# A change to a kernel

A Trainium2 kernel in raw Bass. Each change is traced through the code before it is run; then its result is given, and at the end why.

## The inputs

From the reference program:

~~~python
D_MODEL = 1024
BATCH = 1
SEQ = 256
DEPTH = 1
DEC_BATCH = 1
DEC_SEQ = 1024
PAST_LEN = 128
HEAD_DIM = 64
MIX_WIDTH = D_MODEL
ATTN_WIDTH = MIX_WIDTH // 2
GMLP_WIDTH = MIX_WIDTH - ATTN_WIDTH
N_ATTN_HEADS = ATTN_WIDTH // HEAD_DIM
N_GMLP_GROUPS = GMLP_WIDTH // HEAD_DIM
IN_PROJ_WIDTH = 3 * ATTN_WIDTH + 2 * GMLP_WIDTH
GMLP_CHUNK = 128
DILATED_BRANCHES = ((128, 1), (512, 4), (2048, 16))
ATTN_BLOCK = 64
N_REL_BUCKETS = 32
REL_MAX_DISTANCE = 1024
N_EXPERTS = 16
EC_CAPACITY_FACTOR = 2
D_FF_EXPERT = 2816
DEEPNORM_ALPHA = (2 * DEPTH) ** 0.25
DEEPNORM_BETA = (8 * DEPTH) ** -0.25
LN_EPS = 1e-5
kernel_name = 'hybrid_dilated_attn_gmlp_ec_moe_encoder'
_drawn_inputs = setup_inputs
def setup_inputs(seed: int = 0) -> dict:
    key = jax.random.key(seed)
    ks = jax.random.split(key, 20)
    f32 = jnp.float32
    nrm = lambda k, shape, s: jax.random.normal(k, shape, f32) * s
    return {
        'x_prompt': nrm(ks[0], (BATCH, SEQ, D_MODEL), 1.0),
        'x_sample': nrm(ks[1], (DEC_BATCH, DEC_SEQ, D_MODEL), 1.0),
        'rel_bias_table': nrm(ks[2], (N_REL_BUCKETS, N_ATTN_HEADS), 0.5),
        'w_in': nrm(ks[3], (DEPTH, D_MODEL, IN_PROJ_WIDTH), D_MODEL ** -0.5),
        'b_in': nrm(ks[4], (DEPTH, IN_PROJ_WIDTH), 0.02),
        'gmlp_ln_g': 1.0 + nrm(ks[5], (DEPTH, GMLP_WIDTH), 0.02),
        'gmlp_ln_b': nrm(ks[6], (DEPTH, GMLP_WIDTH), 0.02),
        'gmlp_w_s': nrm(ks[7], (DEPTH, N_GMLP_GROUPS, GMLP_CHUNK, GMLP_CHUNK), GMLP_CHUNK ** -0.5),
        'gmlp_b_s': 1.0 + nrm(ks[8], (DEPTH, N_GMLP_GROUPS, GMLP_CHUNK), 0.02),
        'w_out': nrm(ks[9], (DEPTH, MIX_WIDTH, D_MODEL), MIX_WIDTH ** -0.5 * DEEPNORM_BETA),
        'ln1_g': 1.0 + nrm(ks[10], (DEPTH, D_MODEL), 0.02),
        'ln1_b': nrm(ks[11], (DEPTH, D_MODEL), 0.02),
        'w_router': nrm(ks[12], (DEPTH, D_MODEL, N_EXPERTS), D_MODEL ** -0.5),
        'w_gate': nrm(ks[13], (DEPTH, N_EXPERTS, D_MODEL, D_FF_EXPERT), D_MODEL ** -0.5),
        'w_up': nrm(ks[14], (DEPTH, N_EXPERTS, D_MODEL, D_FF_EXPERT), D_MODEL ** -0.5),
        'w_down': nrm(ks[15], (DEPTH, N_EXPERTS, D_FF_EXPERT, D_MODEL), D_FF_EXPERT ** -0.5 * DEEPNORM_BETA),
        'ln2_g': 1.0 + nrm(ks[16], (DEPTH, D_MODEL), 0.02),
        'ln2_b': nrm(ks[17], (DEPTH, D_MODEL), 0.02),
    }
def setup_inputs(seed=0):
    import zlib
    import numpy as np
    out = dict(_drawn_inputs(seed))
    spreads = {}
    factors = {'b_in': 4.726,
     'gmlp_ln_g': 28.297,
     'gmlp_ln_b': 29.089,
     'gmlp_b_s': 32.613,
     'ln1_b': 2.676,
     'ln2_g': 8.137,
     'ln2_b': 8.21,
     'rel_bias_table': 5.874,
     'ln1_g': 2.688}
    for name, (base, spread) in spreads.items():
        noise = np.random.default_rng([zlib.crc32(name.encode()), seed]).standard_normal(out[name].shape)
        drawn = base * np.exp(spread * noise) if base else spread * noise
        out[name] = __import__('jax').numpy.asarray(drawn.astype(out[name].dtype))
    for name, factor in factors.items():
        out[name] = (out[name] * factor).astype(out[name].dtype)
    return out
~~~

## The kernel

This version passes the check below. Parts that the changes do not touch are left out, as marked.

~~~python
import math
from contextlib import ExitStack
import numpy as np
import concourse.bass as bass
from concourse import mybir
F32 = mybir.dt.float32
F32R = mybir.dt.float32r
U32 = mybir.dt.uint32
ALU = mybir.AluOpType
ACT = mybir.ActivationFunctionType
AX_X = mybir.AxisListType.X
P = 128
D = 1024
KT = D // P
L_PROMPT, L_SAMPLE = 256, 1024
TOKENS = L_PROMPT + L_SAMPLE
TILES = TOKENS // P
PT = L_PROMPT // P
HEADS, HD = 8, 64
# ... lines 20 to 29 left out
BIAS_W = L_SAMPLE - P + L_SAMPLE
# ... lines 31 to 60 left out
    half = N_BUCKETS // 2
# ... lines 62 to 71 left out
def build(nc, a, outs):
    out_prompt, out_sample = outs
    w_in, w_out = a["w_in"][0], a["w_out"][0]
# ... lines 75 to 80 left out
    with ExitStack() as ctx:
        def sem(name):
            return ctx.enter_context(nc.semaphore(name))
        psum = ctx.enter_context(nc.psum_tensor("banks", [P, 8, 512], F32))
        HI, LO = 0, 1
        def place(name, start, *shape, dt=F32):
            with ExitStack() as alone:
                if start:
                    alone.enter_context(nc.sbuf_tensor(name + "_below", [P, start], F32))
                return alone.enter_context(nc.sbuf_tensor(name, [P, *shape], dt))[(slice(None),) * (1 + len(shape))]
        x_parts = place("x_parts", 0, 2, KT, TOKENS, dt=F32R)
# ... lines 92 to 95 left out
        gmT = place("gmT", 32768, AW // P, TOKENS)
        v_rows = place("v_rows", 37888, TILES, AW)
# ... lines 98 to 100 left out
        qT_first = place("qT_first", 43008, 3, TOKENS)
# ... lines 102 to 105 left out
        kT = place("kT", 46848, 4, TOKENS)
        vn = place("vn", 46848, TILES, AW)
        rel_rows = place("rel_rows", 32768, REL)
        rel_bias = place("rel_table", 34816, REL)
# ... lines 110 to 123 stand in the diff
        ln1_g, ln1_b = ln1[:, 0, :], ln1[:, 1, :]
        wr = place("w_router", 27648, KT, 32)
# ... lines 126 to 133 stand in the diff
        x1 = place("x1", 12288, 2, D)
        x1T = place("x1T", 14336, 2, KT, P)
        aff_a = place("aff_rows", 18432, L_SAMPLE // 2)
# ... lines 137 to 188 left out
        s_wh, s_wl, s_xh = sem("win_high"), sem("win_low"), sem("x_high")
        s_oh, s_ol, s_ch = sem("wout_high"), sem("wout_low"), sem("catT_high")
        s_ident, s_table1 = sem("ident_ready"), sem("table_one")
        s_job = sem("job_done")
        s_free = {"act": sem("freed_by_act"), "dve": sem("freed_by_dve")}
        s_rel_out, s_relT = sem("rel_stored"), [sem(f"relT_in{i}") for i in range(2)]
# ... lines 195 to 198 left out
        s_bq = sem("bq_scaled")
# ... lines 200 to 205 stand in the diff
        s_dup = [[sem(f"parts_in{i}{j}") for j in range(2)] for i in range(2)]
        s_zero = sem("zero_rows")
        s_catTc, s_mix = sem("catT_copied"), sem("mix_done")
# ... lines 209 to 211 left out
        s_wr0, s_addup, s_lp, s_lpc = sem("router_zeros"), sem("sum_of_four_ready"), sem("logit_parts_done"), sem("logit_parts_copied")
# ... lines 213 to 229 left out
        jobs = []
        for t in range(TILES + AHEAD):
            if t < TILES:
                jobs += [("xT", (t, i), "dve") for i in range(2)]
            if t >= AHEAD:
                jobs += [("gv", (0, t - AHEAD), "dve")]
        jobs += [("rel", i, "dve") for i in range(4)]
        jobs += [("ws", i, "act") for i in range(2)]
# ... lines 238 to 250 stand in the diff
        for n, (_, _, eng) in enumerate(jobs):
            freed.append(1 + sum(e == eng for _, _, e in jobs[:n]))
        x_jobs = [n for n, j in enumerate(jobs) if j[0] == "xT"]
        rel_jobs = [n for n, j in enumerate(jobs) if j[0] == "rel"]
        unit_jobs = [1 + max(n for n, j in enumerate(jobs) if j[0] == name and
                             (j[1][0] // 2 == half if name in ("q", "k", "gu") else j[1][0] == half))
                     for name, half, _ in WUNITS]
        PAIRS = L_SAMPLE // P // 2
# ... lines 259 to 265 stand in the diff
        def short_no(h):
            return PER_HEAD * h + 2 * SHORT_ROUND + 2
        def short_scored_in(R):
            return 0 <= R < ROUNDS and R % PAIRS == SHORT_ROUND
# ... lines 270 to 275 left out
        for R in range(ROUNDS + 2):
            if R < ROUNDS:
                pair_uses += [("scores", tile_no(R, 0)), ("scores", tile_no(R, 1))]
            if short_scored_in(R - 2):
                pair_uses += [("turned", short_no((R - 2) // PAIRS))]
            if 1 <= R <= ROUNDS:
                pair_uses += [("turned", tile_no(R - 1, 0)), ("turned", tile_no(R - 1, 1))]
        bank_pair = {use: 2 * (n % 3) for n, use in enumerate(pair_uses)}
# ... lines 284 to 295 stand in the diff
                     [(what, c) for what, c in (("k", 0), ("q", 0))]
        REST_OF_PIECE = [{"k": 9, "q": 10}, {"k": 4, "q": 8}]
        PARTS_IN = (3 * 16, 5 * 16)
# ... lines 299 to 306 stand in the diff
            return (i + PT) % TILES
        def pair(e, c):
            first = (7 * e + c) % 3 * 2
# ... lines 310 to 316 left out
        block = ctx.enter_context(nc.Block())
# ... lines 318 to 328 left out
        def _(sp):
# ... lines 330 to 349 left out
            for i in range(2):
                for e in range(AW // P):
                    sp.dma_start(bsT[HD * i:HD * i + HD, e, :],
                                 a["gmlp_b_s"][0, 2 * e + i:2 * e + i + 1, :].to_broadcast([HD, P])).then_inc(s_bs, 16)
            load_win(2)
            sp.wait_ge(s_free["dve"], freed[rel_jobs[-1]])
# ... lines 356 to 369 stand in the diff
            sp.wait_ge(s_wr0, 1)
            sp.dma_start(wr[:, :, 0:EXPERTS], a["w_router"][0].rearrange("(k p) e -> p k e", p=P)).then_inc(s_ln1, 16)
            def load_x(t):
                if t >= 2:
                    sp.wait_ge(s_res, t - 1)
                sp.dma_start(x_again[:, t % 2], token_rows(a["x_prompt"], a["x_sample"], tile_at(t))).then_inc(s_xa[t % 2], 16)
# ... lines 376 to 403 stand in the diff
                if t + 2 < TILES:
# ... lines 405 to 430 left out
        def _(pe):
# ... lines 432 to 434 left out
            def job(name):
                n = jn[0]
                assert jobs[n][0] == name
                if n >= 8:
                    eng, c = jobs[n - 8][2], freed[n - 8]
                    if c > waited[eng]:
                        pe.wait_ge(s_free[eng], c)
                        waited[eng] = c
                jn[0] += 1
                return psum[:, n % 8, :], jobs[n][1]
            def three_parts(out, w_of, x_of, first, last_one):
                for n, (wp, xp) in enumerate(((HI, HI), (HI, LO), (LO, HI))):
                    last = nc.tensor.matmul(out, w_of(wp), x_of(xp), start=first and n == 0, stop=last_one and n == 2)
                return last
# ... lines 449 to 481 left out
            for u, (name, half, _) in enumerate(WUNITS):
                if u == 0:
                    continue
                if (name, half) == ("v", 0):
                    pe.wait_ge(s_free["act"], freed[rel_jobs[-1] + 2])
                    for t in range(TILES):
                        bank, _ = job("gm")
                        pe.wait_ge(s_vn, t + 1)
                        for g in range(8):
                            last = nc.tensor.matmul(bank[HD * (g % 2):HD * (g % 2) + HD, g // 2 * P:(g // 2 + 1) * P],
                                                    vn[:, t, g * HD:(g + 1) * HD], wsT[:, g // 4, g % 4, :], start=True, stop=True)
                        last.then_inc(s_job, 1)
# ... lines 494 to 511 stand in the diff
                    pe.wait_ge(s_scored if what == "scores" else s_ptc, n + 1)
                return bank_pair[use]
            def parts_ready(h, piece):
                if h == 0:
                    pe.wait_ge(s_sh[piece], 3 + piece)
                    pe.wait_ge(s_sl[piece], 2 + piece)
                else:
                    pe.wait_ge(s_dup[h % 2][piece], PARTS_IN[piece] * ((h + 1) // 2))
            def scores(R):
                h, r = divmod(R, PAIRS)
                if r == 0:
                    parts_ready(h, 1)
# ... lines 524 to 533 stand in the diff
                        pe.wait_ge(s_zero, h + 1)
# ... lines 535 to 550 stand in the diff
                pe.wait_ge(s_soft, n + 1)
                b = pair_free(("turned", n))
                for k in range(blocks):
                    last = nc.tensor.transpose(psum[:, b + k // 4, k % 4 * P:(k % 4 + 1) * P], probs[n % 4][:, k * P:(k + 1) * P], ident)
                last.then_inc(s_pt, 1)
            def values(R):
# ... lines 557 to 614 stand in the diff
                    for g in range(4):
# ... lines 616 to 755 left out
        def _(act):
            act.dma_start(rowb, a["b_in"][0:1, 4 * AW:5 * AW].to_broadcast([P, AW])).then_inc(s_rowb, 16)
            act.dma_start(table[0:N_BUCKETS, :], a["rel_bias_table"]).then_inc(s_rel_in, 16)
            def split_win(u):
                act.wait_ge(s_win[u % 2], 16 * (u // 2 + 1))
# ... lines 761 to 766 stand in the diff
                if name == "xT":
                    t, i = arg
                    act.wait_ge(s_job, n + 1)
# ... lines 770 to 797 left out
                else:
                    et, c = arg
                    c0, cn = CH[c]
                    if name == "k" and arg == (0, 0):
                        nc.scalar.mul(b_qk[:, 0:4], b_qk[:, 0:4], -(HD ** -0.5)).then_inc(s_bq, 1)
                    if name == "q" and arg == (0, 0):
                        act.wait_ge(s_bq, 1)
                    dst = (q_tile(et) if name == "q" else kT[:, et, :])[:, c0:c0 + cn]
# ... lines 806 to 829 stand in the diff
                    act.wait_ge(s_pv, group_of[n - 4] + 1)
                b = bank_pair["turned", n]
                src = psum[:, b:b + 2, :].rearrange("p b (k c) -> p (b k) c", c=P)[:, 0:blocks, :]
                nc.scalar.copy(probsT[n % 4][:, 0:blocks, :], src).then_inc(s_ptc, 1)
            def exponent(n):
                act.wait_ge(s_scored, n + 1)
                if n >= 4:
                    act.wait_ge(s_pt, n - 3)
                col = n % 4 * 2
                nc.scalar.activation(probs[n % 4][:, :], scored[:, n % 2, :], ACT.Exp, bias=nmx[:, col:col + 1],
                                     scale=-1.0, accum_out=den[:, col:col + 1]).then_inc(s_probs, 1)
            def short_exponents(h):
                n = short_no(h)
                act.wait_ge(s_scored, n + 1)
                if n >= 4:
                    act.wait_ge(s_pt, n - 3)
                for j in range(PT):
                    col, cols = n % 4 * 2 + j, slice(j * L_PROMPT, (j + 1) * L_PROMPT)
# ... lines 848 to 883 stand in the diff
                    act.wait_ge(s_lp, m + 1)
                    if m >= 1:
                        act.wait_ge(s_log, m)
                    nc.scalar.copy(lpart, psum[:, 1, 0:P]).then_inc(s_lpc, 1)
# ... lines 888 to 989 left out
        def _(dve):
# ... lines 991 to 1006 left out
            def low(out, whole, high):
                return nc.vector.tensor_tensor(out, whole, high.bitcast(F32), ALU.subtract)
# ... lines 1009 to 1013 left out
            for n, (name, arg, eng) in enumerate(jobs):
# ... lines 1015 to 1050 left out
                elif name == "gm":
# ... lines 1052 to 1055 left out
                    tokens = slice(arg * P, (arg + 1) * P)
                    link(nc.vector.tensor_tensor(g, bank, bsT.rearrange("p e q -> p (e q)"), ALU.add))
                    done(nc.vector.tensor_tensor(gmT[:, :, tokens], gmT[:, :, tokens], g.rearrange("p (e q) -> p e q", q=P), ALU.mult))
                elif name == "v":
                    half, t = arg
                    if arg == (0, 0):
                        dve.wait_ge(s_const, 48)
                    cols = slice(half * W_COLS, (half + 1) * W_COLS)
# ... lines 1064 to 1080 stand in the diff
                n = tile_no(R, i)
                dve.wait_ge(s_qk, scores_done(R))
                if n >= 2:
                    dve.wait_ge(s_probs, n - 1)
                if r == 0 and i == 0:
                    dve.wait_ge(s_relT[h % 2], 16 * (h // 2 + 1))
                b = bank_pair["scores", n]
                biased(h, 2 * r + i, psum[:, b:b + 2, :].rearrange("p b c -> p (b c)"), n, slice(0, L_SAMPLE), n % 4 * 2).then_inc(s_scored, 1)
# ... lines 1089 to 1096 left out
            def normalise_probs(n, parts):
                width = (L_SAMPLE, L_PROMPT)[parts - 1]
                dve.wait_ge(s_probs, n + 1)
                if n >= 2:
                    dve.wait_ge(s_soft, n - 1)
                r = rden[:, n % 2 * 2:n % 2 * 2 + parts]
                link(nc.vector.reciprocal(r, den[:, n % 4 * 2:n % 4 * 2 + parts]))
                for j in range(parts):
# ... lines 1105 to 1146 stand in the diff
                r = resid[:, t % 2]
# ... lines 1148 to 1176 left out
            def soft_norm(t):
# ... lines 1178 to 1180 left out
                dve.wait_ge(s_aff, t) if t else dve.wait_ge(s_att, 2 * len(value_groups))
                link(nc.vector.reciprocal(rden[:, 0:1], ssum[:, t % 2:t % 2 + 1]))
                nc.vector.tensor_scalar(aff[:, t % 2, 0:EXPERTS], aff_e[:, t % 2], rden[:, 0:1], None, ALU.mult).then_inc(s_aff, 1)
            def aff_copy(t):
                dve.wait_ge(s_affT, t + 1)
# ... lines 1186 to 1201 stand in the diff
            link(nc.vector.memset(aff_a[0:80, :], -1.0))
# ... lines 1203 to 1338 left out
            for g in range(4):
                on = slice(32 * g, 32 * g + 32)
                ins = nc.vector.scalar_tensor_tensor(xs_p[0:CAP_P, g * QUARTER:(g + 1) * QUARTER], psum[on, short_bank(EXPERTS - 1, NC), 0:QUARTER],
# ... lines 1342 to 1346 left out
            for half in range(2):
                c = slice(512 * half, 512 * half + 512)
                ins = nc.vector.scalar_tensor_tensor(xs[:, c], psum[:, pair(EXPERTS - 1, NC)[half], :], gates[:, 0, EXPERTS - 1:EXPERTS], xs[:, c],
# ... lines 1350 to 1354 left out
        def _(pool):
# ... lines 1356 to 1374 left out
            def take_high_away(h, step):
                what, c0 = REST_STEPS[step]
# ... lines 1377 to 1383 stand in the diff
                    take_high_away(h, step)
# ... lines 1385 to 1457 left out
~~~

## The check

Each version is built for the chip and then run in the instruction-level simulator with its race detector on. The run must end, and the outputs must be finite and agree with the reference within bounds. A version can fail by a data race, a semaphore race, a deadlock, NaN or inf, wrong values, a read of memory that it has not written, or a refusal by the build. The simulator fills memory that was never written with NaN and refuses most reads of bytes that still belong to an earlier tile.

## Change 1, to the kernel above

~~~diff
--- before.py
+++ after.py
@@ -110,14 +110,14 @@
         gln_g, gln_b = gln[:, 0, :], gln[:, 1, :]
         def q_tile(et):
             return qT_first[:, et, :] if et < 3 else qT_last[:, 0, :]
-        relT = place("relT", 0, 2, BIAS_W)
-        scored = place("scored", 3840, 2, L_SAMPLE)
-        probs = [place(f"probs{i}", at, L_SAMPLE) for i, at in enumerate((5888, 6912, 7936, 30976))]
-        probsT = [place(f"probsT{i}", at, KT, P) for i, at in enumerate((8960, 9984, 29952, 18688))]
-        q_parts = place("q_parts", 11008, 2, TOKENS, dt=F32R)
-        k_high = place("k_high", 13568, 2, TOKENS, dt=F32R)
-        k_low = place("k_low", 16128, 2, TOKENS, dt=F32R)
-        q_again = [place(f"q_again{i}", at, P * TILES // 2, dt=F32R) for i, at in enumerate((19712, 32000))]
+        relT = [place(f"relT{i}", at, BIAS_W) for i, at in enumerate((30720, 4352))]
+        scored = place("scored", 6272, 2, L_SAMPLE)
+        probs = [place(f"probs{i}", at, L_SAMPLE) for i, at in enumerate((8320, 9344, 10368, 11392))]
+        probsT = [place(f"probsT{i}", at, KT, P) for i, at in enumerate((12416, 13440, 14464, 15488))]
+        q_parts = [place(f"q_parts{i}", at, TOKENS, dt=F32R) for i, at in enumerate((0, 16512))]
+        k_high = [place(f"k_high{i}", at, TOKENS, dt=F32R) for i, at in enumerate((1280, 17792))]
+        k_low = [place(f"k_low{i}", at, TOKENS, dt=F32R) for i, at in enumerate((2560, 19072))]
+        q_again = [place(f"q_again{i}", at, L_SAMPLE // 2, dt=F32R) for i, at in enumerate((3840, 29952))]
         wout = place("wout_raw", 43008, KT, D)
         attT = place("attT", 20480, HEADS // 2, TOKENS)
         ln1 = place("ln1", 25600, 2, D)
@@ -126,8 +126,8 @@
         lpart = place("logit_parts", 27904, P)
         addup = place("sum_of_four", 28032, EXPERTS)
         x_again = place("x_again", 16384, 2, D)
-        wout_hi = place("wout_hi", 0, KT, D, dt=F32R)
-        wout_lo = place("wout_lo", 37888, KT, D, dt=F32R)
+        wout_front = place("wout_parts_front", 0, 8, D, dt=F32R)
+        wout_back = place("wout_parts_back", 37888, 8, D, dt=F32R)
         catT = place("catT_parts", 28672, 2, 2, KT, P, dt=F32R)
         ax1 = place("ax1", 8192, 2, D)
         resid = place("resid", 10240, 2, D)
@@ -200,6 +200,7 @@
         s_qk, s_scored, s_probs = sem("qk_done"), sem("scored"), sem("probs_ready")
         s_soft = sem("probs_normalised")
         s_pt, s_ptc, s_pv, s_att = sem("probsT_done"), sem("probsT_copied"), sem("pv_done"), sem("att_out")
+        s_wout_gm = sem("wout_gm_in")
         s_wout, s_ln1, s_xa = sem("wout_in"), sem("ln1_in"), [sem(f"x_again{i}") for i in range(2)]
         s_sh, s_sl = [sem(f"first_head_high{i}") for i in range(2)], [sem(f"first_head_low{i}") for i in range(2)]
         s_kq, s_rest = sem("qk_high"), sem("qk_rest")
@@ -238,13 +239,17 @@
         CH = [(0, 512), (512, 512), (1024, 256)]
         BLOCKS = [("gv", 4 * AW), ("gu", 3 * AW), ("v", 2 * AW), ("k", AW), ("q", 0)]
         WUNITS = [(name, half, c + half * W_COLS) for name, c in BLOCKS for half in range(AW // W_COLS)]
+        LAST_UNIT = WUNITS[-1][0:2]
         for name, half, _ in WUNITS:
             if (name, half) == ("v", 0):
                 jobs += [("gm", t, "dve") for t in range(TILES)]
             if (name, half) == ("gv", 0):
                 continue
             if name in ("q", "k", "gu"):
-                jobs += [(name, (2 * half + j, c), "act") for j in range(2) for c in range(3)]
+                if (name, half) == LAST_UNIT:
+                    jobs += [(name, (2 * half + j, c), "act") for c in range(3) for j in range(2)]
+                else:
+                    jobs += [(name, (2 * half + j, c), "act") for j in range(2) for c in range(3)]
             else:
                 jobs += [(name, (half, t), "dve") for t in range(TILES)]
         freed = []
@@ -259,7 +264,7 @@
         ROUNDS = HEADS * PAIRS
         PER_HEAD = 2 * PAIRS + 1
         SHORT_ROUND = 1
-        S_COL, S_TILE = L_PROMPT, PT
+        S_TILE = PT
         def tile_no(R, i):
             h, r = divmod(R, PAIRS)
             return PER_HEAD * h + 2 * r + i + (r > SHORT_ROUND)
@@ -284,12 +289,27 @@
         used_before = {use: pair_uses[n - 3] for n, use in enumerate(pair_uses) if n >= 3}
         value_groups = []
         for R in range(ROUNDS):
+            if R == ROUNDS - 2:
+                value_groups.append((short_no(HEADS - 1),))
             value_groups.append((tile_no(R, 0), tile_no(R, 1)))
-            if short_scored_in(R - 1):
+            if short_scored_in(R - 1) and R < ROUNDS - 2:
                 value_groups.append((short_no((R - 1) // PAIRS),))
         group_of = {n: g for g, tiles in enumerate(value_groups) for n in tiles}
         taken_out = [2 * g for g in range(len(value_groups))]
+        def value_bank(R):
+            return 7 if R == ROUNDS - 1 else 6
         PIECES = [(0, L_PROMPT), (L_PROMPT, L_SAMPLE)]
+        OF_PIECE = [slice(L_SAMPLE, TOKENS), slice(0, L_SAMPLE)]
+        def parts_col(token):
+            return (token - L_PROMPT) % TOKENS
+        W_ORDER = [4, 5, 6, 7, 0, 1, 2, 3]
+        W_HOME = {(HI, 4): (wout_front, 0), (HI, 5): (wout_front, 1), (LO, 4): (wout_front, 2), (LO, 5): (wout_front, 3),
+                  (HI, 6): (wout_front, 4), (HI, 7): (wout_front, 5), (HI, 0): (wout_front, 6), (HI, 1): (wout_front, 7),
+                  (LO, 6): (wout_back, 0), (LO, 7): (wout_back, 1), (LO, 0): (wout_back, 2), (LO, 1): (wout_back, 3),
+                  (HI, 2): (wout_back, 4), (LO, 2): (wout_back, 5), (HI, 3): (wout_back, 6), (LO, 3): (wout_back, 7)}
+        def w_out_part(part, k):
+            block, i = W_HOME[part, k]
+            return block[:, i, :]
         HIGH_STEPS = [(what, piece) for piece in (1, 0) for what in ("k", "q")]
         HIGH_AT = {0: (0,), 1: (1,), 2: (2, 3)}
         REST_STEPS = [(what, c) for what in ("k", "q") for c in range(L_PROMPT, TOKENS, L_PROMPT)] + \
@@ -299,8 +319,7 @@
         def halves(h):
             return slice(HD * (h % 2), HD * (h % 2) + HD), slice(HD - HD * (h % 2), 2 * HD - HD * (h % 2))
         def again_tiles(h):
-            first = S_TILE + (S_TILE + 1 - h % 2) % 2
-            return first // 2, slice(first, TILES, 2)
+            return slice(1 - h % 2, L_SAMPLE // P, 2)
         def by_tiles(t):
             return t.rearrange("p (t c) -> p t c", c=P)
         def tile_at(i):
@@ -356,14 +375,15 @@
             sp.dma_start(rel_d[:, :], rel_bias[0:HEADS, :]).then_inc(s_rel_out, 16)
             for n in range(3, len(WUNITS)):
                 load_win(n)
-            sp.wait_ge(s_job, len(jobs))
-            sp.wait_ge(s_rel_out, 16)
             def load_relT(h):
                 if h >= 2:
                     sp.wait_ge(s_scored, PER_HEAD * (h - 1))
                 src = bass.AP(tensor=rel_d.tensor, offset=h * REL, ap=[[1, P], [1, BIAS_W]])
-                sp.dma_start(relT[:, h % 2, :], src).then_inc(s_relT[h % 2], 16)
+                sp.dma_start(relT[h % 2], src).then_inc(s_relT[h % 2], 16)
+            sp.wait_ge(s_rel_out, 16)
+            sp.wait_ge(s_wl, len(WUNITS))
             load_relT(0)
+            sp.wait_ge(s_job, len(jobs))
             load_relT(1)
             for i, name in enumerate(("ln1_g", "ln1_b")):
                 sp.dma_start(ln1[:, i, :], a[name][0:1, :].to_broadcast([P, D])).then_inc(s_ln1, 16)
@@ -376,28 +396,34 @@
             def copy_parts(h, piece):
                 here, there = halves(h)
                 slot, (c0, cn) = h % 2, PIECES[piece]
-                cols, done = slice(c0, c0 + cn), s_dup[h % 2][piece]
+                tokens, cols, done = slice(c0, c0 + cn), OF_PIECE[piece], s_dup[h % 2][piece]
                 sp.wait_ge(s_kq, len(HIGH_STEPS) * (h - 1) + HIGH_STEPS.index(("k", piece)) + 1)
-                sp.dma_start(k_high[there, slot, cols].bitcast(F32), k_high[here, slot, cols].bitcast(F32)).then_inc(done, 16)
+                sp.dma_start(k_high[slot][there, cols].bitcast(F32), k_high[slot][here, cols].bitcast(F32)).then_inc(done, 16)
                 if piece == 1:
-                    first, tiles = again_tiles(h)
                     sp.wait_ge(s_kq, len(HIGH_STEPS) * (h - 1) + HIGH_STEPS.index(("q", piece)) + 1)
-                    sp.dma_start(by_tiles(q_again[slot][there, :].bitcast(F32))[:, first:first + PAIRS, :],
-                                 by_tiles(q_parts[here, slot, :].bitcast(F32))[:, tiles, :]).then_inc(done, 16)
+                    sp.dma_start(by_tiles(q_again[slot][there, :].bitcast(F32)),
+                                 by_tiles(q_parts[slot][here, cols].bitcast(F32))[:, again_tiles(h), :]).then_inc(done, 16)
                 sp.wait_ge(s_rest, len(REST_STEPS) * (h - 1) + REST_OF_PIECE[piece]["k"])
                 for half in (here, there)[0:1 + piece]:
-                    sp.dma_start(k_low[half, slot, cols].bitcast(F32), kT[here, h // 2, cols]).then_inc(done, 16)
+                    sp.dma_start(k_low[slot][half, cols].bitcast(F32), kT[here, h // 2, tokens]).then_inc(done, 16)
                 sp.wait_ge(s_rest, len(REST_STEPS) * (h - 1) + REST_OF_PIECE[piece]["q"])
-                sp.dma_start(q_parts[there, slot, cols].bitcast(F32), q_tile(h // 2)[here, cols]).then_inc(done, 16)
+                sp.dma_start(q_parts[slot][there, cols].bitcast(F32), q_tile(h // 2)[here, tokens]).then_inc(done, 16)
+            w_rows = w_out.rearrange("(k p) f -> p k f", p=P)
             for h in range(1, HEADS):
                 for piece in (1, 0):
                     copy_parts(h, piece)
                 if h + 1 < HEADS:
                     load_relT(h + 1)
+                if h == 4:
+                    for piece in range(2):
+                        sp.wait_ge(s_dup[0][piece], PARTS_IN[piece])
+                        sp.wait_ge(s_dup[1][piece], PARTS_IN[piece] * 2)
+                    sp.dma_start(wout[:, 4:6, :], w_rows[:, 4:6, :]).then_inc(s_wout_gm, 16)
             for piece in range(2):
                 sp.wait_ge(s_dup[1][piece], PARTS_IN[piece] * (HEADS // 2))
-            sp.dma_start(wout[:, :, :], w_out.rearrange("(k p) f -> p k f", p=P)).then_inc(s_wout, 16)
-            sp.wait_ge(s_qk, (PAIRS + 1) * HEADS)
+            sp.dma_start(wout[:, 6:8, :], w_rows[:, 6:8, :]).then_inc(s_wout, 16)
+            sp.dma_start(wout[:, 0:4, :], w_rows[:, 0:4, :]).then_inc(s_wout, 16)
+            sp.wait_ge(s_pv, len(value_groups))
             load_x(0)
             load_x(1)
             for t in range(TILES):
@@ -494,18 +520,19 @@
                 pe.wait_ge(s_wl, u + 1)
                 w = win_parts[:, :, u % 2]
                 if name in ("q", "k", "gu"):
-                    for j in range(2):
-                        for c0, cn in CH:
-                            bank, _ = job(name)
-                            for k in range(KT):
-                                last = three_parts(bank[:, 0:cn], lambda p: w[:, p, k, j * P:(j + 1) * P],
-                                                   lambda p: x_parts[:, p, k, c0:c0 + cn], k == 0, k == KT - 1)
-                            last.then_inc(s_job, 1)
+                    for _ in range(6):
+                        bank, (et, c) = job(name)
+                        j, (c0, cn) = et % 2, CH[c]
+                        for k in range(KT):
+                            last = three_parts(bank[:, 0:cn], lambda p: w[:, p, k, j * P:(j + 1) * P],
+                                               lambda p: x_parts[:, p, k, c0:c0 + cn], k == 0, k == KT - 1)
+                        last.then_inc(s_job, 1)
                 else:
                     for t in range(TILES):
                         rows_unit(name, w, t)
-            for eng in ("act", "dve"):
-                pe.wait_ge(s_free[eng], sum(e == eng for _, _, e in jobs))
+            freed_in_all = {eng: sum(e == eng for _, _, e in jobs) for eng in ("act", "dve")}
+            pe.wait_ge(s_free["act"], freed_in_all["act"] - 2)
+            pe.wait_ge(s_free["dve"], freed_in_all["dve"])
             def pair_free(use):
                 if use in used_before:
                     what, n = used_before[use]
@@ -524,10 +551,10 @@
                 first = [0, 0]
                 for i in range(2):
                     first[i] = pair_free(("scores", tile_no(R, i)))
-                    q0 = (S_TILE + 2 * r + i) * P
+                    q0 = (2 * r + i) * P
                     for c in range(2):
-                        nc.tensor.matmul(psum[:, first[i] + c, :], q_parts[:, h % 2, q0:q0 + P],
-                                         k_high[:, h % 2, S_COL + c * 512:S_COL + c * 512 + 512], start=True, stop=False)
+                        nc.tensor.matmul(psum[:, first[i] + c, :], q_parts[h % 2][:, q0:q0 + P],
+                                         k_high[h % 2][:, c * 512:c * 512 + 512], start=True, stop=False)
                 if r == SHORT_ROUND:
                     parts_ready(h, 0)
                     if h < 2:
@@ -535,16 +562,16 @@
                     if h:
                         pe.wait_ge(s_scored, short_no(h - 1) + 1)
                     for j in range(PT):
-                        out, q = psum[:, 7, j * L_PROMPT:(j + 1) * L_PROMPT], q_parts[:, h % 2, j * P:(j + 1) * P]
-                        nc.tensor.matmul(out, q, k_high[:, h % 2, 0:L_PROMPT], start=True, stop=False)
-                        last = nc.tensor.matmul(out, q, k_low[:, h % 2, 0:L_PROMPT], start=False, stop=True)
+                        q0 = parts_col(j * P)
+                        out, q = psum[:, 7, j * L_PROMPT:(j + 1) * L_PROMPT], q_parts[h % 2][:, q0:q0 + P]
+                        nc.tensor.matmul(out, q, k_high[h % 2][:, OF_PIECE[0]], start=True, stop=False)
+                        last = nc.tensor.matmul(out, q, k_low[h % 2][:, OF_PIECE[0]], start=False, stop=True)
                     last.then_inc(s_qk, 1)
                 for c in range(2):
                     for i in range(2):
-                        half, tile = slice(HD * i, HD * i + HD), S_TILE + 2 * r + i
-                        q = q_parts[half, h % 2, tile * P:(tile + 1) * P] if i == h % 2 else \
-                            q_again[h % 2][half, tile // 2 * P:(tile // 2 + 1) * P]
-                        last = nc.tensor.matmul(psum[:, first[i] + c, :], q, k_low[half, h % 2, S_COL + c * 512:S_COL + c * 512 + 512],
+                        half, tile = slice(HD * i, HD * i + HD), 2 * r + i
+                        q = q_parts[h % 2][half, tile * P:(tile + 1) * P] if i == h % 2 else q_again[h % 2][half, r * P:(r + 1) * P]
+                        last = nc.tensor.matmul(psum[:, first[i] + c, :], q, k_low[h % 2][half, c * 512:c * 512 + 512],
                                                 start=False, stop=True)
                 last.then_inc(s_qk, 1)
             def turn_probs(n, blocks):
@@ -557,58 +584,72 @@
                 h = R // PAIRS
                 tiles = tile_no(R, 0), tile_no(R, 1)
                 pe.wait_ge(s_ptc, tiles[1] + 1)
-                pe.wait_ge(s_att, taken_out[group_of[tiles[0]]])
+                bank = value_bank(R)
+                if bank == 6:
+                    pe.wait_ge(s_att, taken_out[group_of[tiles[0]]])
+                else:
+                    pe.wait_ge(s_scored, short_no(HEADS - 1) + 1)
                 for k in range(KT):
                     for i in range(2):
-                        last = nc.tensor.matmul(psum[HD * i:HD * i + HD, 6, 0:P], v_rows[:, S_TILE + k, h * HD:(h + 1) * HD],
+                        last = nc.tensor.matmul(psum[HD * i:HD * i + HD, bank, 0:P], v_rows[:, S_TILE + k, h * HD:(h + 1) * HD],
                                                 probsT[tiles[i] % 4][:, k, :], start=k == 0, stop=k == KT - 1)
                 last.then_inc(s_pv, 1)
             def short_values(h):
                 n = short_no(h)
                 pe.wait_ge(s_ptc, n + 1)
+                if h == HEADS - 1:
+                    pe.wait_ge(s_att, taken_out[group_of[n]])
                 for k in range(PT):
                     for j in range(PT):
                         last = nc.tensor.matmul(psum[HD * j:HD * j + HD, 6, P:2 * P], v_rows[:, k, h * HD:(h + 1) * HD],
                                                 probsT[n % 4][:, PT * j + k, :], start=k == 0, stop=k == PT - 1)
                 last.then_inc(s_pv, 1)
-            for R in range(ROUNDS + 2):
-                if R < ROUNDS:
-                    scores(R)
+            for R in range(ROUNDS):
+                scores(R)
+                if R == 0:
+                    pe.wait_ge(s_free["act"], freed_in_all["act"])
                 if R >= 2:
                     values(R - 2)
                 if short_scored_in(R - 3):
                     short_values((R - 3) // PAIRS)
                 if short_scored_in(R - 2):
                     turn_probs(short_no((R - 2) // PAIRS), PT * PT)
-                if 1 <= R <= ROUNDS:
+                if R >= 1:
                     turn_probs(tile_no(R - 1, 0), KT)
                     turn_probs(tile_no(R - 1, 1), KT)
-            pe.wait_ge(s_att, 2 * len(value_groups))
-            pe.wait_ge(s_ln1, 48)
-            pe.wait_ge(s_addup, 1)
+            short_values(HEADS - 1)
+            turn_probs(tile_no(ROUNDS - 1, 0), KT)
+            turn_probs(tile_no(ROUNDS - 1, 1), KT)
+            values(ROUNDS - 2)
+            values(ROUNDS - 1)
             def mix(t, j):
                 if j == 0:
                     pe.wait_ge(s_catTc, t + 1)
                     if t >= 2:
                         pe.wait_ge(s_res, t - 1)
-                for k in range(KT):
+                for n, k in enumerate(W_ORDER):
                     if t == 0 and j == 0:
-                        pe.wait_ge(s_ol, k + 1)
-                    if j == 0 and k == 2 and t >= 2:
+                        pe.wait_ge(s_ol, n + 1)
+                    if j == 0 and n == 2 and t >= 2:
                         logits(t - 2)
-                    if j == 1 and k == KT // 2 and t >= 1:
+                    if j == 1 and n == KT // 2 and t >= 1:
                         x1_transposes(t - 1)
                     last = three_parts(psum[:, 2 + 2 * (t % 2) + j, :], lambda p: catT[:, p, t % 2, k, :],
-                                       lambda p: (wout_hi, wout_lo)[p][:, k, j * 512:(j + 1) * 512], k == 0, k == KT - 1)
+                                       lambda p: w_out_part(p, k)[:, j * 512:(j + 1) * 512], n == 0, n == KT - 1)
                 if j == 1:
                     last.then_inc(s_mix, 1)
             def x1_transposes(t):
                 pe.wait_ge(s_x1, t + 1)
+                if t == 0:
+                    pe.wait_ge(s_att, 2 * len(value_groups))
                 for k in range(KT):
                     last = nc.tensor.transpose(psum[:, 6 + k // 4, k % 4 * P:(k % 4 + 1) * P], x1[:, t % 2, k * P:(k + 1) * P], ident)
                 last.then_inc(s_x1T, 1)
             def logit_parts(t):
                 pe.wait_ge(s_x1Tc, t + 1)
+                if t == 0:
+                    pe.wait_ge(s_ln1, 48)
+                    pe.wait_ge(s_addup, 1)
                 if t >= 1:
                     pe.wait_ge(s_affTc, t)
                 for j in range(2):
@@ -761,6 +802,15 @@
                 if u >= 2:
                     act.wait_ge(s_job, unit_jobs[u - 2])
                 nc.scalar.copy(win_parts[:, HI, u % 2], win_raw[:, u % 2]).then_inc(s_wh, 1)
+            def first_high(piece):
+                (c0, cn), (here, there) = PIECES[piece], halves(0)
+                tokens, cols = slice(c0, c0 + cn), OF_PIECE[piece]
+                nc.scalar.copy(k_high[0][here, cols], kT[here, 0, tokens]).then_inc(s_sh[piece], 1)
+                nc.scalar.copy(q_parts[0][here, cols], q_tile(0)[here, tokens]).then_inc(s_sh[piece], 1)
+                nc.scalar.copy(k_high[0][there, cols], kT[here, 0, tokens]).then_inc(s_sh[piece], 1)
+                if piece == 1:
+                    nc.scalar.copy(by_tiles(q_again[0][there, :]),
+                                   by_tiles(q_tile(0)[here, tokens])[:, again_tiles(0), :]).then_inc(s_sh[piece], 1)
             split_win(0)
             gel, unit = 0, 2
             for n, (name, arg, eng) in enumerate(jobs):
@@ -806,24 +856,16 @@
                     b = b_qk[:, et:et + 1] if name == "q" else b_qk[:, 4 + et:5 + et]
                     nc.scalar.activation(dst, bank[:, 0:cn], ACT.Identity, bias=b,
                                          scale=-(HD ** -0.5) if name == "q" else 1.0).then_inc(s_free["act"], 1)
-            def first_high(piece):
-                (c0, cn), (here, there) = PIECES[piece], halves(0)
-                cols = slice(c0, c0 + cn)
-                nc.scalar.copy(k_high[here, 0, cols], kT[here, 0, cols]).then_inc(s_sh[piece], 1)
-                nc.scalar.copy(q_parts[here, 0, cols], q_tile(0)[here, cols]).then_inc(s_sh[piece], 1)
-                nc.scalar.copy(k_high[there, 0, cols], kT[here, 0, cols]).then_inc(s_sh[piece], 1)
-                if piece == 1:
-                    first, tiles = again_tiles(0)
-                    nc.scalar.copy(by_tiles(q_again[0][there, :])[:, first:first + PAIRS, :],
-                                   by_tiles(q_tile(0)[here, :])[:, tiles, :]).then_inc(s_sh[piece], 1)
+                    if n == len(jobs) - 3:
+                        first_high(1)
             def split_high(h, step):
                 what, piece = HIGH_STEPS[step]
                 c0, cn = PIECES[piece]
-                here, cols = halves(h)[0], slice(c0, c0 + cn)
+                here = halves(h)[0]
                 if h >= 2 and step == 0:
                     act.wait_ge(s_qk, (PAIRS + 1) * (h - 1))
-                src = (q_tile(h // 2) if what == "q" else kT[:, h // 2, :])[here, cols]
-                nc.scalar.copy((q_parts if what == "q" else k_high)[here, h % 2, cols], src).then_inc(s_kq, 1)
+                src = (q_tile(h // 2) if what == "q" else kT[:, h // 2, :])[here, c0:c0 + cn]
+                nc.scalar.copy((q_parts if what == "q" else k_high)[h % 2][here, OF_PIECE[piece]], src).then_inc(s_kq, 1)
             def probs_copy(n, blocks):
                 act.wait_ge(s_pt, n + 1)
                 if n >= 4:
@@ -848,36 +890,52 @@
                     ins = nc.scalar.activation(probs[n % 4][:, cols], scored[:, n % 2, cols], ACT.Exp, bias=nmx[:, col:col + 1],
                                                scale=-1.0, accum_out=den[:, col:col + 1])
                 ins.then_inc(s_probs, 1)
+            def cat_copy(t):
+                if t >= 2:
+                    act.wait_ge(s_mix, t - 1)
+                tokens = slice(tile_at(t) * P, (tile_at(t) + 1) * P)
+                nc.scalar.copy(catT[:, HI, t % 2, 4:8], gmT[:, :, tokens])
+                nc.scalar.copy(catT[:, HI, t % 2, 0:4], attT[:, :, tokens]).then_inc(s_ch, 1)
+            def wout_high(k):
+                nc.scalar.copy(w_out_part(HI, k), wout[:, k, :]).then_inc(s_oh, 1)
             act.wait_ge(s_free["act"], sum(e == "act" for _, _, e in jobs))
             act.wait_ge(s_job, len(jobs))
-            for piece in (1, 0):
-                first_high(piece)
+            first_high(0)
             for R in range(ROUNDS + 1):
+                if R == ROUNDS - 1:
+                    act.wait_ge(s_att, taken_out[group_of[tile_no(ROUNDS - PAIRS, 0)]] + 2)
+                    cat_copy(0)
                 if R < ROUNDS:
                     exponent(tile_no(R, 0))
                 if short_scored_in(R - 2):
                     probs_copy(short_no((R - 2) // PAIRS), PT * PT)
+                if R == ROUNDS - 1:
+                    exponent(tile_no(R, 1))
                 if R >= 1:
                     probs_copy(tile_no(R - 1, 0), KT)
                     probs_copy(tile_no(R - 1, 1), KT)
-                if R < ROUNDS:
+                if R < ROUNDS - 1:
                     exponent(tile_no(R, 1))
                 if short_scored_in(R):
                     short_exponents(R // PAIRS)
                 if R // PAIRS + 1 < HEADS:
                     for step in HIGH_AT.get(R % PAIRS, ()):
                         split_high(R // PAIRS + 1, step)
-            def cat_copy(t):
-                if t >= 2:
-                    act.wait_ge(s_mix, t - 1)
-                tokens = slice(tile_at(t) * P, (tile_at(t) + 1) * P)
-                nc.scalar.copy(catT[:, HI, t % 2, 0:4], attT[:, :, tokens])
-                nc.scalar.copy(catT[:, HI, t % 2, 4:8], gmT[:, :, tokens]).then_inc(s_ch, 1)
+                if R == ROUNDS - PAIRS:
+                    act.wait_ge(s_wout_gm, 16)
+                    act.wait_ge(s_qk, (PAIRS + 1) * (HEADS - 1))
+                    wout_high(4)
+                if R == ROUNDS - 2:
+                    wout_high(5)
+            act.wait_ge(s_wout, 32)
+            act.wait_ge(s_scored, PER_HEAD * HEADS)
+            for k in W_ORDER[2:]:
+                if k == 2:
+                    act.wait_ge(s_pv, len(value_groups))
+                if k == 3:
+                    act.wait_ge(s_ol, W_ORDER.index(1) + 1)
+                wout_high(k)
             act.wait_ge(s_att, 2 * len(value_groups))
-            act.wait_ge(s_wout, 16)
-            cat_copy(0)
-            for k in range(KT):
-                nc.scalar.copy(wout_hi[:, k, :], wout[:, k, :]).then_inc(s_oh, 1)
             for t in range(TILES + 2):
                 if t >= 2:
                     m = t - 2
@@ -1064,17 +1122,17 @@
                     done(nc.vector.tensor_tensor(v_rows[:, t, cols], bank[:, 0:W_COLS], v_bias[:, cols], ALU.add))
             def first_low(piece):
                 (c0, cn), (here, there) = PIECES[piece], halves(0)
-                cols = slice(c0, c0 + cn)
+                tokens, cols = slice(c0, c0 + cn), OF_PIECE[piece]
                 dve.wait_ge(s_sh[piece], 1)
-                low(k_low[here, 0, cols], kT[here, 0, cols], k_high[here, 0, cols]).then_inc(s_sl[piece], 1)
+                low(k_low[0][here, cols], kT[here, 0, tokens], k_high[0][here, cols]).then_inc(s_sl[piece], 1)
                 dve.wait_ge(s_sh[piece], 2)
-                low(q_parts[there, 0, cols], q_tile(0)[here, cols], q_parts[here, 0, cols]).then_inc(s_sl[piece], 1)
+                low(q_parts[0][there, cols], q_tile(0)[here, tokens], q_parts[0][here, cols]).then_inc(s_sl[piece], 1)
                 if piece == 1:
-                    low(k_low[there, 0, cols], kT[here, 0, cols], k_high[here, 0, cols]).then_inc(s_sl[piece], 1)
+                    low(k_low[0][there, cols], kT[here, 0, tokens], k_high[0][here, cols]).then_inc(s_sl[piece], 1)
             def biased(h, qt, src, n, cols, col):
                 hi = qt * P + L_SAMPLE - 1
                 lo = hi - (cols.stop - cols.start - 1)
-                return nc.vector.tensor_tensor_reduce(out=scored[:, n % 2, cols], in0=src, in1=relT[:, h % 2, lo:hi + 1][:, ::-1], scale=1.0,
+                return nc.vector.tensor_tensor_reduce(out=scored[:, n % 2, cols], in0=src, in1=relT[h % 2][:, lo:hi + 1][:, ::-1], scale=1.0,
                                                       scalar=3e38, op0=ALU.add, op1=ALU.min, accum_out=nmx[:, col:col + 1])
             def add_bias(R, i):
                 h, r = divmod(R, PAIRS)
@@ -1105,42 +1163,54 @@
                     pr = probs[n % 4][:, j * width:(j + 1) * width]
                     ins = nc.vector.tensor_scalar(pr, pr, r[:, j:j + 1], None, ALU.mult)
                 ins.then_inc(s_soft, 1)
-            def attended(h, first_tile, group, c0):
+            def attended(h, first_tile, group, bank, c0):
                 dve.wait_ge(s_pv, group + 1)
                 for i in range(2):
                     t0 = (first_tile + i) * P
                     nc.vector.tensor_copy(attT[HD * (h % 2):HD * (h % 2) + HD, h // 2, t0:t0 + P],
-                                          psum[HD * i:HD * i + HD, 6, c0:c0 + P]).then_inc(s_att, 1)
+                                          psum[HD * i:HD * i + HD, bank, c0:c0 + P]).then_inc(s_att, 1)
+            def cat_low(t):
+                dve.wait_ge(s_ch, t + 1)
+                tokens = slice(tile_at(t) * P, (tile_at(t) + 1) * P)
+                low(catT[:, LO, t % 2, 4:8], gmT[:, :, tokens], catT[:, HI, t % 2, 4:8])
+                low(catT[:, LO, t % 2, 0:4], attT[:, :, tokens], catT[:, HI, t % 2, 0:4]).then_inc(s_catTc, 1)
+            def wout_low(k):
+                dve.wait_ge(s_oh, W_ORDER.index(k) + 1)
+                low(w_out_part(LO, k), wout[:, k, :], w_out_part(HI, k)).then_inc(s_ol, 1)
+            def long_attended(R):
+                attended(R // PAIRS, S_TILE + 2 * (R % PAIRS), group_of[tile_no(R, 0)], value_bank(R), 0)
+            def short_attended(h):
+                attended(h, 0, group_of[short_no(h)], 6, P)
+            first_low(1)
             dve.wait_ge(s_job, len(jobs))
-            for piece in (1, 0):
-                first_low(piece)
+            first_low(0)
             for slot in range(2):
-                nc.vector.memset(k_low[halves(slot)[1], slot, 0:L_PROMPT].bitcast(F32), 0.0).then_inc(s_zero, 1)
+                nc.vector.memset(k_low[slot][halves(slot)[1], OF_PIECE[0]].bitcast(F32), 0.0).then_inc(s_zero, 1)
             nc.vector.memset(wr, 0.0).then_inc(s_wr0, 1)
-            for R in range(ROUNDS + 2):
-                if R < ROUNDS:
-                    add_bias(R, 0)
-                if 1 <= R <= ROUNDS:
+            for R in range(ROUNDS):
+                add_bias(R, 0)
+                if R >= 1:
                     normalise_probs(tile_no(R - 1, 1), 1)
-                if R < ROUNDS:
-                    add_bias(R, 1)
+                add_bias(R, 1)
                 if short_scored_in(R - 1):
                     normalise_probs(short_no((R - 1) // PAIRS), PT)
                 if short_scored_in(R):
                     add_short_bias(R // PAIRS)
+                if short_scored_in(R - 3):
+                    dve.wait_ge(s_pv, group_of[short_no((R - 3) // PAIRS)] + 1)
                 if R >= 2:
-                    if short_scored_in(R - 3):
-                        dve.wait_ge(s_pv, group_of[short_no((R - 3) // PAIRS)] + 1)
-                    attended((R - 2) // PAIRS, S_TILE + 2 * ((R - 2) % PAIRS), group_of[tile_no(R - 2, 0)], 0)
-                    if short_scored_in(R - 3):
-                        attended((R - 3) // PAIRS, 0, group_of[short_no((R - 3) // PAIRS)], P)
-                if R < ROUNDS:
-                    normalise_probs(tile_no(R, 0), 1)
-            def cat_low(t):
-                dve.wait_ge(s_ch, t + 1)
-                tokens = slice(tile_at(t) * P, (tile_at(t) + 1) * P)
-                low(catT[:, LO, t % 2, 0:4], attT[:, :, tokens], catT[:, HI, t % 2, 0:4])
-                low(catT[:, LO, t % 2, 4:8], gmT[:, :, tokens], catT[:, HI, t % 2, 4:8]).then_inc(s_catTc, 1)
+                    long_attended(R - 2)
+                if short_scored_in(R - 3):
+                    short_attended((R - 3) // PAIRS)
+                normalise_probs(tile_no(R, 0), 1)
+                if R == ROUNDS - 2:
+                    wout_low(4)
+            normalise_probs(tile_no(ROUNDS - 1, 1), 1)
+            short_attended(HEADS - 1)
+            cat_low(0)
+            wout_low(5)
+            long_attended(ROUNDS - 2)
+            long_attended(ROUNDS - 1)
             def layer_norm_1(t):
                 dve.wait_ge(s_mix, t + 1)
                 dve.wait_ge(s_xa[t % 2], 16 * (t // 2 + 1))
@@ -1186,16 +1256,14 @@
                 half, col = divmod(t, 4)
                 dst = aff_a[32 * half:32 * half + EXPERTS, col * P:(col + 1) * P]
                 nc.vector.tensor_copy(dst, psum[0:EXPERTS, 1, 0:P]).then_inc(s_affTc, 1)
+            for k in W_ORDER[2:]:
+                if k in (2, 3):
+                    dve.wait_ge(s_ol, W_ORDER.index(k - 2) + 1)
+                wout_low(k)
             dve.wait_ge(s_ln1, 48)
             link(nc.vector.tensor_tensor(addup, ident[:, 0:EXPERTS], ident[:, 32:32 + EXPERTS], ALU.add))
             link(nc.vector.tensor_tensor(addup, addup, ident[:, 64:64 + EXPERTS], ALU.add))
             nc.vector.tensor_tensor(addup, addup, ident[:, 96:96 + EXPERTS], ALU.add).then_inc(s_addup, 1)
-            cat_low(0)
-            for k in range(KT):
-                dve.wait_ge(s_oh, k + 1)
-                if k >= 5:
-                    dve.wait_ge(s_ol, k - 4)
-                low(wout_lo[:, k, :], wout[:, k, :], wout_hi[:, k, :]).then_inc(s_ol, 1)
             dve.wait_ge(s_ol, KT)
             link(nc.vector.memset(aff, 0.0))
             link(nc.vector.memset(top[0:80], 0.0))
@@ -1377,7 +1445,7 @@
                 here, cols = halves(h)[0], slice(c0, c0 + L_PROMPT)
                 pool.wait_ge(s_kq, len(HIGH_STEPS) * (h - 1) + HIGH_STEPS.index((what, int(c0 > 0))) + 1)
                 whole = (q_tile(h // 2) if what == "q" else kT[:, h // 2, :])[here, cols]
-                high = (q_parts if what == "q" else k_high)[here, h % 2, cols]
+                high = (q_parts if what == "q" else k_high)[h % 2][here, parts_col(c0):parts_col(c0) + L_PROMPT]
                 nc.gpsimd.tensor_tensor(whole, whole, high.bitcast(F32), ALU.subtract).then_inc(s_rest, 1)
             for h in range(1, HEADS):
                 for step in range(len(REST_STEPS)):
~~~

### Trace

1. Hunks in order.
- Placement: `relT`, `q_parts`, `k_high` and `k_low` become per-slot lists at new columns. `q_again`, `scored`, `probs` and `probsT` move.
- `wout_front` and `wout_back` replace `wout_hi` and `wout_lo`.
- `s_wout_gm` is new. The last unit's jobs run c-outer.
- `value_groups` moves short 7 before round 30. `value_bank` gives bank 7 to round 31.
- `OF_PIECE`, `parts_col`, `W_ORDER` and `W_HOME` are new.
- SP: early `load_relT(0)`, wout in three DMAs, `load_x` behind `s_pv`.
- PE: last-unit loop, early `scores(0)`, new tail, `mix` by `W_ORDER`.
- ACT: `first_high(1)` inside the job loop, early `cat_copy(0)`, split `wout_high`.
- DVE: early `first_low(1)`, moved attended calls, `wout_low`.
- Pool: indexing.

2. Columns in words per partition. Slot 0: `q_parts` 0–1280, `k_high` to 2560, `k_low` to 3840, `q_again` to 4352. Then `relT[1]` to 6272, `scored` to 8320, `probs` to 12416, `probsT` to 16512, slot 1 to 20352. `q_again[1]` is 29952–30464 and `relT[0]` 30720–32640. No two of these overlap, and `attT` starts at 20480.

3. Does `first_high(1)` overwrite live `x_parts` (0–20480)? It runs after job len-3. The two jobs left have c=2, tokens 1024–1279. They read 1024–1280 of each 1280-word row. The writes are 0–1024, 1280–2304 and 3840–4352; `first_low(1)` adds 2560–3584. All hit tokens below 1024. Piece 0 goes to columns 1024–1280 only after `act.wait_ge(s_job, len(jobs))`. Closed for PE.

4. Who wrote what `first_high(1)` reads? `q_tile(0)` tokens 256–1279 come from ACT jobs of unit q half 0, which are len-12 to len-7, j-outer. Its c=2 is job len-10. ACT has `s_job` at len-2 at best, and PE at job len-3 has waited on `freed[len-11]`. So no printed semaphore covers job len-10. The old code had `act.wait_ge(s_free["act"], ...)` before this read; it now stands after it. Seven activations intervene on a FIFO engine. The Trainium skill's VectorE page says program order does not make an adjacent same-engine read-after-write safe, but for DVE it also lists one intervening op as removing the stale read. Possible report, not certain; lines 770–797 are left out.

5. Early `scores(0)`. There are 20+10+4+2+76 = 112 jobs, so the last two banks are 6 and 7. `scores(0)` uses banks 0–3, and the full `s_free["act"]` wait precedes bank 7 in `scores(1)`. `s_sh[1]` gets 4 and `s_sl[1]` gets 3, as `parts_ready` asks. Closed.

6. `copy_parts` counts: piece 0 has 3 DMAs (48), piece 1 has 5 (80). `again_tiles` gives four tiles, which is 512 columns. `parts_col(256)` is 0 and `parts_col(0)` is 1024. Closed.

7. Early wout 4:6 lands at 47104–49152, in `kT` tiles 0 and 1 (heads 0–3). SP waits `s_dup[0]` for one head and `s_dup[1]` for two. Could head 4's DMAs fill head 2's count? Head 4's `split_high` waits `s_qk` 15, so head 2 had already been scored, after `parts_ready(2)`. Closed. For 6:8, head 6's reads of `kT` tile 3 precede ACT's head 7 splits through the scores of rounds 24–26. Closed.

8. Group order: PE and DVE both end 29, short 7, 30, 31, as `value_groups` does. `short_values(7)` waits for 29 taken out. `values(30)` waits for the short. `values(31)` in bank 7 waits `s_scored` for short 7. Closed.

9. Deadlock at round 31: ACT's `cat_copy(0)` needs `long_attended(28)`, issued by DVE in round 30. `exponent(71)` needs `s_pt` 68 (short 67 turned) and `s_scored` 72. PE's turn of 67 needs `s_ptc` from round 30. `probs_copy(71)` needs the short-7 `s_pv`, which PE issues before turning 71. It drains.

10. `catT`, from 28672: HI slot 0 ends at 29696, clear of `q_again[1]`. LO slot 0 overlays `relT[0]`, last read for head 6 and followed by many self-waits. HI4 and HI5 (0–2048) wait `s_qk` 35, so slot 0 is dead. HI6 to HI1 (4096–8192) wait `s_scored` 72, and the exponents finished before `probs_copy(71)` could proceed. `v_rows` is overwritten only after all of `s_pv`. Closed.

11. The tail of `wout_back` enters the raw weights. Raw k is at 43008+1024k. Block 5 (LO2) is 43008, which is raw 0. Block 6 (HI3) is 44032, raw 1. Block 7 (LO3) is 45056, raw 2.
- `wout_low(2)` waits `s_ol` 5, which is low(0). Correct.
- ACT's HI3 waits `s_ol` 6, which is low(1). Correct.
- `wout_low(3)` writes raw 2 and waits `W_ORDER.index(k - 2) + 1` = 6, which is low(1). The reader of raw 2 is low(2), whose count is 7.

12. Does another wait order low(2) before low(3)? `s_oh` 8 comes from ACT's high(3), which itself waited only for `s_ol` 6. No path reaches 7. The two are adjacent on DVE: low(2) reads `wout[:, 2, :]` while low(3) writes those same 1024 words. Could queue order suffice? The skill says a next DVE op that is held waits for the pipe to empty, a start gap and not a visibility fence, and that one not held starts earlier; it does not say how the detector treats a same-engine write after read. The passing code self-waits in just this case: `dve.wait_ge(s_ol, k - 4)` before the old overwrite, `s_soft` before `rden` is rewritten, and `s_aff` before the next reciprocal. That points to a detector wanting the semaphore, though it may be caution.

13. `mix` counts `s_ol` by position in `W_ORDER`, which matches. Banks 2–5 are free after `s_ptc` 72. `x1_transposes(0)` waits for all of `s_att` before banks 6 and 7. `load_x` at 16384 overlaps `probsT[3]` and slot 1, and `s_pv` covers both. Closed.

14. Weighing. Layout, counts, groups and deadlock close. Two same-engine orderings lack a semaphore: ACT's read of `q_tile(0)` c=2 in `first_high(1)`, met first, and low(3) overwriting raw 2 one count too early. Data order in the pipe would probably still give right values, so the failure, if any, is a reported data race. The forecast leans that way, with a real chance that in-order engines are accepted.

Verdict before the run: it fails with a data race (chance of passing: 46 in 100).

### Result

The version failed with a data race.

~~~text
RaceCondition: Single-core race (core 0)
READ(qT_first) without proper synchronization with prior op WRITE(qT_first) which is Activation instruction #82, but this READ is only synchronized with Activation instructions through #81.
Prior Instruction I-19440 : ACT Activation wait:S[job_done]>=103 out=[dt.float32@qT_first_set+1024:[[3840, 128], [1, 256]]] in=[dt.float32@banks_set+3072:[[4096, 128], [1, 256]], dt.float32@b_qk_set:[[8, 128], [1, 1]], -0.125, 0] func=ActivationFunctionType.Identity  update:S[freed_by_act]++1
Current Instruction I-19456 : ACT TensorCopy out=[dt.float32r@q_parts0_set:[[1280, 64], [1, 1024]]] in=[dt.float32@qT_first_set+256:[[3840, 64], [1, 1024]]]  update:S[first_head_high1]++1
~~~

## Trying a fix

Step 4 found it: `job_done` 103 is job len-10, `first_head_high1` marks the copy in `first_high(1)`, and ACT is ordered only through #81, not #82. Waiting for `freed[n]` before that call covers both sources. Steps 11 and 12's short `s_ol` count is the same slip, mended too.

~~~diff
--- before.py
+++ after.py
@@ -858,4 +858,5 @@
                                          scale=-(HD ** -0.5) if name == "q" else 1.0).then_inc(s_free["act"], 1)
                     if n == len(jobs) - 3:
+                        act.wait_ge(s_free["act"], freed[n])
                         first_high(1)
             def split_high(h, step):
@@ -1259,5 +1260,5 @@
             for k in W_ORDER[2:]:
                 if k in (2, 3):
-                    dve.wait_ge(s_ol, W_ORDER.index(k - 2) + 1)
+                    dve.wait_ge(s_ol, W_ORDER.index((0, 2)[k - 2]) + 1)
                 wout_low(k)
             dve.wait_ge(s_ln1, 48)
~~~

`freed[n]` counts every ACT job through the current one, so all writes of `q_tile(0)` and `kT` tile 0 precede the copies. `wout_low(3)` now waits for `s_ol` 7, after `wout_low(2)` has read raw 2. Both waits name increments already issued on their own engine, so neither can deadlock. The remaining risk is a later overlap, in the new tail or with left-out buffers, that the first report hid. Chance of passing: 77 in 100.

The patched version passed the check.

The run confirms that the patched version passes; it was not run on a chip. It cures the reported fault. `freed[n]` orders somewhat more than needed: it waits for every ACT job through 109, where `freed[len(jobs) - 10]` already covers the sources. The `s_ol` hunk is sound by the code, but no run tested it alone.

## Why change 1 failed

The deciding rule shows in the message: a read needs a semaphore path, or an explicit drain between, even from the same engine's earlier write. Before the change, the full `act.wait_ge(s_free["act"], ...)` stood ahead of `first_high(1)` and gave that path.

A chip is unlikely to be harmed. Seven activations and one copy stand between write and read on a FIFO engine, and the ScalarE page gives about 93 ns of overlap between neighbours; the stale reads measured on the VectorE page vanish with one intervening DVE op. Not run on a chip.

The trace in hindsight. The forecast was right. Step 4 decided it, and the message confirms its count. Step 4 left the report open, as "Possible report, not certain"; the result settles that ACT queue order does not satisfy the detector, even across eight instructions. Its doubt about left-out lines fell away. Step 12's second gap stays untested alone: the failing version waits for `s_ol` 6 before low(3) overwrites raw 2, while the patched version waits for 7. Whether the detector would have reported that pair was not run.

To carry over. When a copy is hoisted ahead of a full self-wait on its engine, find the newest write it reads and count how far the remaining waits, including bank reuse on another engine, reach back; here they stopped one job short.
